# A change to a kernel

A Trainium2 kernel in raw Bass. Each change is traced through the code before it is run; then its result is given, and at the end why.

## The inputs

From the reference program:

~~~python
D_MODEL = 1024
BATCH = 1
SEQ = 1024
DEPTH = 1
RET_HEADS = 4
RET_DK = 128
RET_DV = 256
GLA_HEADS = 4
GLA_DK = 128
GLA_DV = 256
GLA_GATE_RANK = 16
GLA_GATE_NORMALIZER = 16.0
CHUNK = 128
N_BRANCHES = 2
N_EXPERTS = 16
EC_CAPACITY_FACTOR = 2
D_FF = 2816
ROPE_THETA = 10000.0
NORM_EPS = 1e-6
RET_QK = RET_HEADS * RET_DK
RET_V = RET_HEADS * RET_DV
GLA_QK = GLA_HEADS * GLA_DK
GLA_V = GLA_HEADS * GLA_DV
IN_SPLITS = (RET_QK, RET_QK, RET_V, RET_V,
             GLA_QK, GLA_QK, GLA_V, GLA_V, 2 * GLA_GATE_RANK,
             N_BRANCHES * D_MODEL)
D_IN = sum(IN_SPLITS)
kernel_name = 'hybrid_retention_gla_ec_moe_encoder'
_drawn_inputs = setup_inputs
def setup_inputs(seed: int = 0) -> dict:
    key = jax.random.key(seed)
    ks = jax.random.split(key, 24)
    L, D = DEPTH, D_MODEL
    f32 = jnp.float32
    def dense(k, shape, fan_in):
        return jax.random.normal(k, shape, f32) * fan_in ** -0.5
    def gain(k, shape):
        return 1.0 + 0.02 * jax.random.normal(k, shape, f32)
    gamma0 = 1.0 - 2.0 ** (-5.0 - np.arange(RET_HEADS))
    logit0 = jnp.asarray(np.log(gamma0) - np.log1p(-gamma0), f32)
    return {
        'x': jax.random.normal(ks[0], (BATCH, SEQ, D), f32),
        'positions': jnp.broadcast_to(jnp.arange(SEQ, dtype=jnp.int32), (BATCH, SEQ)),
        'norm_mix': gain(ks[1], (L, D)),
        'w_in': dense(ks[2], (L, D, D_IN), D),
        'ret_decay_fwd': logit0 + 0.05 * jax.random.normal(ks[3], (L, RET_HEADS), f32),
        'ret_decay_bwd': logit0 + 0.05 * jax.random.normal(ks[4], (L, RET_HEADS), f32),
        'ret_norm': gain(ks[5], (L, RET_V)),
        'gla_gate_w_fwd': dense(ks[6], (L, GLA_GATE_RANK, GLA_QK), GLA_GATE_RANK),
        'gla_gate_b_fwd': 0.1 * jax.random.normal(ks[7], (L, GLA_QK), f32),
        'gla_gate_w_bwd': dense(ks[8], (L, GLA_GATE_RANK, GLA_QK), GLA_GATE_RANK),
        'gla_gate_b_bwd': 0.1 * jax.random.normal(ks[9], (L, GLA_QK), f32),
        'gla_norm': gain(ks[10], (L, GLA_V)),
        'w_branch_ret': dense(ks[11], (L, RET_V, D), RET_V),
        'w_branch_gla': dense(ks[12], (L, GLA_V, D), GLA_V),
        'w_out': dense(ks[13], (L, D, D), D),
        'norm_ffn': gain(ks[14], (L, D)),
        'w_router': dense(ks[15], (L, D, N_EXPERTS), D),
        'w_gate': dense(ks[16], (L, N_EXPERTS, D, D_FF), D),
        'w_up': dense(ks[17], (L, N_EXPERTS, D, D_FF), D),
        'w_down': dense(ks[18], (L, N_EXPERTS, D_FF, D), D_FF),
        'norm_final': gain(ks[19], (D,)),
    }
def setup_inputs(seed=0):
    import zlib
    import numpy as np
    out = dict(_drawn_inputs(seed))
    spreads = {}
    factors = {'ret_norm': 5.868,
     'gla_gate_b_fwd': 4.179,
     'gla_gate_b_bwd': 4.279,
     'gla_norm': 6.069,
     'norm_ffn': 3.961,
     'norm_final': 2.833}
    for name, (base, spread) in spreads.items():
        noise = np.random.default_rng([zlib.crc32(name.encode()), seed]).standard_normal(out[name].shape)
        drawn = base * np.exp(spread * noise) if base else spread * noise
        out[name] = jnp.asarray(drawn.astype(out[name].dtype))
    for name, factor in factors.items():
        out[name] = (out[name] * factor).astype(out[name].dtype)
    return out
~~~

## The kernel

This version passes the check below. Parts that the changes do not touch are left out, as marked.

~~~python
import itertools
from contextlib import ExitStack
import numpy as np
import concourse.bass as bass
from concourse import mybir
ALU = mybir.AluOpType
ACT = mybir.ActivationFunctionType
F32 = mybir.dt.float32
F32R = mybir.dt.float32r
I32 = mybir.dt.int32
U32 = mybir.dt.uint32
AX_X = mybir.AxisListType.X
P = 128
SEQ = 1024
D = 1024
NT = SEQ // P
# ... lines 17 to 21 left out
EXPERTS = 16
D_FF = 2816
CAPACITY = 2 * SEQ // EXPERTS
# ... lines 25 to 37 left out
AREA_FIRST = 8 * KC * SEQ
def make_constants():
# ... lines 40 to 56 left out
    c[:, C_TOKEN:C_TOKEN + NT] = np.arange(SEQ).reshape(NT, P).T
# ... lines 58 to 84 left out
def mixer(nc, sems, x_in, res_in, x, consts, norm_mix, w_in, decay, ret_norm, positions, gate_w, gate_b, gla_norm, w_branches,
# ... lines 86 to 90 left out
    HALF = SEQ // 2
    TURNED, PAIR = 4, 2 * P
# ... lines 93 to 156 left out
    with ExitStack() as ctx:
        sb = lambda n, s, d=F32: ctx.enter_context(nc.sbuf_tensor(f"m_{n}", s, d))
        sem = lambda n: sems.enter_context(nc.semaphore(f"m_{n}"))
        psum = lambda n, s: ctx.enter_context(nc.psum_tensor(f"m_{n}", s, F32))
        store_at = nc.sbuf_base - 4 * SEQ
        low_stack = nc.alloc_sbuf_tensor_at("m_low_stack", [P, SEQ], F32R, offset=store_at)
        fwd_stack = nc.alloc_sbuf_tensor_at("m_fwd_stack", [P, HEADS * DK], F32R,
                                            offset=store_at - 4 * N_CONST + 4 * C_AHEAD)
        hT = [sb(f"hT{k}", [P, KC, SEQ], F32R) for k in range(2)]
        hT_at = nc.sbuf_base - 8 * KC * SEQ
        area = sb("area", [P, 20992])
        area_at = nc.sbuf_base - 4 * 20992
        assert area_at == hT_at + AREA_FIRST
        w_raw = [sb(f"w_raw{s}", [P, 1024]) for s in range(RAW)]
        w_part = [[sb(f"w_part{s}{k}", [P, 1024], F32R) for k in range(2)] for s in range(SLOTS)]
        lit_sb = sb("lit", [P, 4, HALF])
        lit_at = nc.sbuf_base - 4 * 4 * HALF
        stage = sb("stage", [P, 4, HALF])
        stage_at = nc.sbuf_base - 4 * 4 * HALF
        gate_raw = sb("gate_raw", [P, HEADS * DK])
        gate_stack = [fwd_stack, sb("bwd_stack", [P, HEADS * DK], F32R)]
        gate_bias = sb("gate_bias", [P, 2, HEADS])
        gains = [sb(f"gain{b}", [P, KC]) for b in range(2)]
        mix_gain = sb("mix_gain", [P, KC])
        ffn_gain = sb("ffn_gain", [P, KC])
        router = sb("router", [P, KC, EXPERTS])
        stat = sb("stat", [P, 6, NT])
        bn = sb("bn", [P, NT, 6])
        mv = sb("mv", [P, NT, 2])
        small = sb("small", [P, 4, NT])
        dec_ret = sb("dec_ret", [P, 2, HEADS])
        dec_gla = sb("dec_gla", [P, 2, NT])
        cols = sb("cols", [P, HEADS, 2])
        lg = sb("lg", [P, 2, HEADS])
        lt = sb("lt", [P, 4, 2, HEADS])
        logit = sb("logit", [P, NT, EXPERTS])
        peak = sb("peak", [P, 3, NT])
        counts = lit_sb[:, 3, 0:5 * NT].rearrange("p (t k) -> p t k", k=5)
        rank = lit_sb[:, 3, 5 * NT:6 * NT]
        proj = [psum(f"proj{b}", [P, HALF]) for b in range(2)]
        work = [psum(f"work{b}", [P, HALF]) for b in range(2)]
        out = psum("out", [P, NT, DV])
        def at(n, base, first, shape, d=F32):
            return nc.alloc_sbuf_tensor_at(f"m_{n}", shape, d, offset=base + 4 * first)
        w_part.append([at(f"w_part{SLOTS}{k}", stage_at, 1024 * k, [P, 1024], F32R) for k in range(2)])
        diag = at("diag", stage_at, 0, [P, TURNED, P])
        ones = at("ones", area_at, 5120, [P, P])
        qk_raw = at("qk_raw", area_at, 0, [P, 2, SEQ])
        swapped_sb = at("swapped", area_at, 0, [P, 4, HALF])
        curve = at("curve", area_at, 2048, [P, 2, SEQ])
        tmp = at("tmp", area_at, 4096, [P, 2, SEQ])
        qd = at("qd", area_at, 6144, [P, 2, SEQ])
        kd = at("kd", area_at, 8192, [P, 2, SEQ])
        qw = at("qw", area_at, 10240, [P, 2, SEQ])
        kw = at("kw", area_at, 12288, [P, NT, 2, DK])
        o_n = at("o_n", area_at, 12288, [P, NT, DV])
        v_sb = at("v", area_at, 14336, [P, NT, DV])
        probs_ret = at("probs_ret", area_at, 4096, [P, NT, P])
        probs_gla = at("probs_gla", area_at, 6144, [P, NT, P])
        states = at("states", area_at, 17408, [P, 2, NT - 1, DV])
        oT = [at(f"oT{k}", area_at, 16384 + 2048 * k, [P, 2, SEQ], F32R) for k in range(2)]
        rows = at("rows", area_at, 7168, [P, HEADS, 2, P])
        dists = at("dists", area_at, 9216, [P, HEADS, P])
        x_sb = at("x", area_at, 12288, [P, NT, D])
        junk = at("junk", area_at, 11264, [P, D])
        pos_i = at("pos_i", area_at, 10240, [P, SEQ], I32)
        merged = at("merged", area_at, 0, [P, KC, SEQ])
        mT = [at(f"mT{k}", area_at, 8192 * k, [P, KC, SEQ], F32R) for k in range(2)]
        gla_sum = at("gla_sum", area_at, 16384, [P, 4, HALF])
        gain_row = at("gain_row", area_at, 18432, [P, D])
# ... lines 227 to 232 stand in the diff
        w_spare = [at(f"w_spare{s}", area_at, 16384 + 1024 * s, [P, 1024]) for s in range(RAW)]
        x_t = at("x_mid", hT_at, 0, [P, NT, D])
        h2 = at("h2", hT_at, 8192, [P, 4, D])
        xT_sb = at("xT", hT_at, 12288, [P, 4, D])
        x_high = [at(f"x_high{m}", hT_at, 12288 + 2048 * m, [P, KC, 2, P], F32R) for m in range(2)]
        x_low = [at("x_low0", area_at, 16384, [P, KC, 2, P], F32R), at("x_low1", hT_at, 10240, [P, KC, 2, P], F32R)]
        shares = at("shares", lit_at, HALF, [P, 2, PAIR])
        fold = at("fold", lit_at, 2 * HALF, [P, EXPERTS])
        router_stack = at("router_stack", lit_at, 2 * HALF + EXPERTS, [P, KC, 2 * EXPERTS], F32R)
        RANKS = 2 * RANK
        COPIES = P // RANKS
        ident = cst[:, C_IDENT:C_IDENT + P]
        const_in = sem("const_in")
        gain_in = sem("gain_in")
        ones_ready = sem("ones_ready")
        small_in = sem("small_in")
        table_in = sem("table_in")
        gate_in = sem("gate_in")
        w_loaded = [sem(f"w_loaded{s}") for s in range(RAW)]
        w_high = sem("w_high")
        second_high = sem("second_high")
        w_split = sem("w_split")
        x_squared = sem("x_squared")
        x_meaned = sem("x_meaned")
        x_rooted = sem("x_rooted")
        x_normed = sem("x_normed")
        h_high = sem("h_high")
        proj_done = sem("proj_done")
        proj_taken = [sem(f"proj_taken{b}") for b in range(2)]
        work_done = sem("work_done")
        work_taken = [sem(f"work_taken{b}") for b in range(2)]
        v_done = sem("v_done")
        v_taken = sem("v_taken")
        swapped = sem("swapped")
        roped = sem("roped")
        q_weighted = sem("q_weighted")
        z_read = sem("z_read")
        decay_logs = sem("decay_logs")
        diff_done = sem("diff_done")
        exp_done = sem("exp_done")
        keys_weighted = sem("keys_weighted")
        out_done = sem("out_done")
        squares_done = sem("squares_done")
        rooted = sem("rooted")
        out_normed = sem("out_normed")
        o_high = sem("o_high")
        lit_used = sem("lit_used")
        lit_ready = sem("lit_ready")
        summed = [sem(f"summed{s}") for s in range(4)]
        r_in = [sem(f"r_in{j}") for j in range(KC)]
        g_in = [sem(f"g_in{s}") for s in range(4)]
        gated = sem("gated")
        m_high = sem("m_high")
        m_split = sem("m_split")
        angles_done = sem("angles_done")
# ... lines 288 to 297 left out
        mid_squared = sem("mid_squared")
# ... lines 299 to 310 left out
        counted = sem("counted")
# ... lines 312 to 319 left out
        row = out[:, 0:4, :].rearrange("p a e -> p (a e)")
        first_list = proj[1][:, 256:256 + P]
        LATE, COUNTS_AHEAD = NT - 2, 22
        def ahead_of(t):
            return ahead[t // 4][:, t % 4, :]
        def late_sum(t):
            return proj[1][:, 128:128 + P] if t == LATE else out[:, NT - 2, 0:P]
# ... lines 327 to 374 left out
        def raw_block(n, copies):
# ... lines 376 to 378 left out
            return a.rearrange("p (c n) -> p c n", c=KC).unsqueeze(2).to_broadcast([P, KC, copies, RANKS])
# ... lines 380 to 392 left out
        def _(sp):
# ... lines 394 to 434 left out
            sp.dma_start(pos_i[:], positions.to_broadcast([P, SEQ])).then_inc(table_in, 16)
            for k in range(2):
                sp.dma_start(lg[:, k, :], decay[k].to_broadcast([P, HEADS])).then_inc(table_in, 16)
# ... lines 438 to 447 left out
            for t in range(NT):
                sp.wait_ge(mid_taken, NT + t + 1)
                sp.dma_start(x_mid[t * P:(t + 1) * P, :], x_t[:, t, :]).then_inc(x_stored, 16)
                for k in range(OPENING):
                    if t == (6, 6, 7)[k]:
                        sp.wait_ge(x_stored, 16 * 7)
                        sp.wait_ge(mid_squared, NT + 2 * (k + 1))
# ... lines 455 to 460 left out
        def _(pool):
# ... lines 462 to 498 left out
            for u in range(16):
# ... lines 500 to 504 left out
                if u == 3:
                    pool.dma_start(gain_row[:], norm_ffn.to_broadcast([P, D])).then_inc(row_in, 16)
# ... lines 507 to 520 left out
        def _(act):
            chain = Chain(act, act_chain)
            split = itertools.chain((0,), itertools.count(2))
            def split_high():
# ... lines 525 to 527 left out
                nc.scalar.activation(part_block(n, 0, COPIES - 1), raw_block(n, COPIES - 1), ACT.Copy).then_inc(w_high, 1)
            def square(t):
# ... lines 530 to 532 left out
                nc.scalar.activation(junk[:], x_sb[:, t, :], ACT.Square, accum_out=stat[:, 0, t:t + 1]
# ... lines 534 to 538 left out
            def h_high_of(m):
                for kc in range(KC):
                    u = ("N", 0, 4 * m + kc // 2)
                    wait_work(act, u)
                    at = (kc % 2) * PAIR
                    nc.scalar.activation(hT[0][:, kc, m * PAIR:(m + 1) * PAIR], work_bank(u)[:, at:at + PAIR], ACT.Copy,
                                         scale=mix_gain[:, kc:kc + 1]).then_inc(h_high, 1)
            def take_first_qk(i):
# ... lines 547 to 551 left out
                nc.scalar.activation(swapped_sb[0:h0, 2 * w + half, :], proj_bank(u)[h0:DK, :], ACT.Copy, scale=scale)
                nc.scalar.activation(swapped_sb[h0:DK, 2 * w + half, :], proj_bank(u)[0:h0, :], ACT.Copy, scale=scale
                                     ).then_inc(swapped, 1)
                proj_took(nc.scalar.activation((qd, kd)[w][:, 0, at], proj_bank(u)[:], ACT.Copy, scale=scale), u)
            def take_qk(hd, i):
# ... lines 557 to 561 left out
                if is_ret(hd):
                    act.wait_ge(roped, 4 * (hd - 1) + i + 1)
                    h0 = DK // 2
                    nc.scalar.activation(swapped_sb[0:h0, i, :], proj_bank(u)[h0:DK, :], ACT.Copy, scale=scale)
                    nc.scalar.activation(swapped_sb[h0:DK, i, :], proj_bank(u)[0:h0, :], ACT.Copy, scale=scale
                                         ).then_inc(swapped, 1)
                else:
# ... lines 569 to 572 left out
                    proj_took(nc.scalar.activation(qk_raw[:, w, at], proj_bank(u)[:], ACT.Copy, scale=scale), u)
            def take_rank(half):
                u = ("L", 0, half)
                wait_proj(act, u)
                nc.scalar.activation(low_stack[:, half * HALF:(half + 1) * HALF], proj_bank(u)[:], ACT.Copy
                                     ).then_inc(low_high, 1)
            def take_v(hd, m):
# ... lines 580 to 582 left out
                nc.scalar.activation(v_sb[:, 2 * m:2 * m + 2, :], out[:, 2 * m:2 * m + 2, :], ACT.Copy
                                     ).then_inc(v_taken, 1)
            def take_sum(hd, i):
# ... lines 586 to 589 left out
                proj_took(nc.scalar.activation(stage[:, n % 4], proj_bank(u)[:], ACT.Copy), u)
            def light(u):
# ... lines 592 to 595 left out
                proj_took(nc.scalar.activation(lit_sb[:, n % 4], proj_bank(u)[:], ACT.Silu if u[0] == "C" else
                                               ACT.Sigmoid), u)
            def high_of_flip(hd, i):
# ... lines 599 to 601 left out
                nc.scalar.activation(oT[0][:, i // 2, at], lit_sb[:, n % 4], ACT.Copy).then_inc(o_high, 1)
            def take_keys(hd):
                for i in range(2):
# ... lines 605 to 607 left out
                    for k in range(2):
                        ins = nc.scalar.activation(kw[:, 4 * i:4 * i + 4, k, :], src, ACT.Copy,
# ... lines 610 to 757 left out
            def high_of_merged(i):
                act.wait_ge(gated, i + 1)
                at = slice((i % 2) * HALF, (i % 2) * HALF + HALF)
                nc.scalar.activation(mT[0][:, i // 2, at], gla_sum[:, i % 4], ACT.Copy).then_inc(m_high, 1)
# ... lines 762 to 768 left out
            def square_mid(t, c):
                act.wait_ge(mid_taken, NT * c + t + 1)
                if c or t:
                    act.wait_ge(mid_squared, NT * c + t)
                nc.scalar.activation(lit_sb[:, 0], x_t[:, t, c * HALF:(c + 1) * HALF], ACT.Square,
                                     accum_out=stat[:, c, t:t + 1]).then_inc(mid_squared, 1)
            def copy_x(t, c):
                u = ("X", t, c)
                wait_work(act, u)
                if t < 4:
                    nc.scalar.activation(x_high[t // 2][:, 4 * c:4 * c + 4, t % 2, :],
                                         work_bank(u)[:].rearrange("p (k n) -> p k n", n=P), ACT.Copy
                                         ).then_inc(m_high, 1)
                    return
                if c == 0:
                    act.wait_ge(routed, t - 3)
                work_took(nc.scalar.activation(xT_sb[:, t % 4, c * HALF:(c + 1) * HALF], work_bank(u)[:], ACT.Copy), u)
            def take_shares(m):
                act.wait_ge(routed, 2 * (m + 1))
                nc.scalar.activation(shares[0:2 * EXPERTS, m, :], proj[1][0:2 * EXPERTS, m * PAIR:(m + 1) * PAIR], ACT.Copy
                                     ).then_inc(m_high, 1)
            def root_mid(g):
                act.wait_ge(mid_meaned, g + 1)
                at = slice(*MID_GROUPS[g])
                nc.scalar.activation(stat[:, 2, at], stat[:, 3, at], ACT.Sqrt).then_inc(mid_rooted, 1)
            for _ in range(4):
                split_high()
            square_mid(0, 0)
            square_mid(1, 0)
            split_high()
            for t in range(2):
                copy_x(t, 0)
                square_mid(2 + t, 0)
            for _ in range(4):
                split_high()
            for t in range(4, NT):
                square_mid(t, 0)
            def exp_of(part):
                act.wait_ge(shifted, part + 1)
                nc.scalar.activation(logit[:, SOFT[part], :], logit[:, SOFT[part], :], ACT.Exp).then_inc(exped, 1)
            for t in range(NT - 1):
                if t in (2, 4):
                    take_shares(t // 2 - 1)
                square_mid(t, 1)
                for g, (_, end) in enumerate(MID_GROUPS):
                    if end == t + 1:
                        root_mid(g)
                if t == 4:
                    exp_of(0)
                    nc.scalar.activation(small[:, 2, 0:1], cst[:, C_ONE:C_ONE + 1], ACT.Sqrt)
                if t == NT - 2:
                    exp_of(1)
                copy_x(t, 1)
                if t + 2 < NT:
                    copy_x(t + 2, 0)
            nc.scalar.activation(small[:, 1, 0:1], cst[:, C_ONE:C_ONE + 1], ACT.Sqrt)
            square_mid(NT - 1, 1)
            copy_x(NT - 1, 1)
            root_mid(len(MID_GROUPS) - 1)
            nc.scalar.activation(small[:, 0, 0:1], cst[:, C_ONE:C_ONE + 1], ACT.Exp)
            exp_of(2)
            act.wait_ge(h_stored[(NT - 1) % 4], 16)
            nc.scalar.activation(h2[:, (NT - 1) % 4], x_t[:, NT - 1, :], ACT.Copy, scale=stat[:, 4, NT - 1:NT]
                                 ).then_inc(row_scaled, 1)
            act.wait_ge(affinity_cleared, 1)
            for b in range(2):
# ... lines 835 to 840 stand in the diff
            split = itertools.count()
            def split_low():
                n = next(split)
                if n == 1:
                    dve.wait_ge(second_high, 1)
                else:
                    dve.wait_ge(w_high, max(n, 1))
                nc.vector.tensor_tensor(part_block(n, 1, 1), raw_block(n, 1), part_block(n, 0, 1), ALU.subtract
                                        ).then_inc(w_split, 1)
            def root_of_x(g):
                at = slice(*GROUPS[g])
                dve.wait_ge(x_squared, GROUPS[g][1])
                nc.vector.tensor_scalar(stat[:, 3, at], stat[:, 0, at], 1.0 / D, EPS, ALU.mult, ALU.add
                                        ).then_inc(x_meaned, 1)
                dve.wait_ge(x_rooted, g + 1)
                inverse_root(nc, chain, stat[:, 2, at], stat[:, 1, at], stat[:, 3, at], stat[:, 4, at])
            def scale_x(t):
                if t < TURNED:
                    to, of = diag[:, t, :], ident
                else:
                    to = of = x_sb[:, t, :]
                nc.vector.tensor_scalar(to, of, stat[:, 2, t:t + 1], None, ALU.mult).then_inc(x_normed, 1)
            def h_low_of(m):
                for kc in range(KC):
                    u = ("N", 0, 4 * m + kc // 2)
                    dve.wait_ge(h_high, 8 * m + 2 * (kc // 2) + 2)
                    at, of = (slice(None), kc, slice(m * PAIR, (m + 1) * PAIR)), (kc % 2) * PAIR
                    ins = nc.vector.scalar_tensor_tensor(out=hT[1][at], in0=work_bank(u)[:, of:of + PAIR],
                                                         scalar=mix_gain[:, kc:kc + 1], in1=hT[0][at],
                                                         op0=ALU.mult, op1=ALU.subtract)
                    if kc % 2:
                        work_took(ins, u)
            def rope_first(w):
                dst = (qd, kd)[w][:, 0, :]
                other = swapped_sb[:, 2 * w:2 * w + 2, :].rearrange("p a n -> p (a n)")
                for half in range(2):
                    wait_proj_taken(dve, ("A", 0, qk_order(0).index((w, half))))
                nc.vector.tensor_tensor(dst, dst, curve[:, 0, :], ALU.mult)
                chain.link(nc.vector.tensor_tensor(other, other, curve[:, 1, :], ALU.mult))
                nc.vector.tensor_tensor(dst, dst, other, ALU.add).then_inc(roped, 2)
            def rope(hd, i):
                u = ("A", hd, i)
                w, half = qk_order(hd)[i]
                at = slice(half * HALF, half * HALF + HALF)
                dst = (qd, kd)[w][:, 0, at]
                dve.wait_ge(swapped, 4 * hd + i + 1)
                proj_took(nc.vector.scalar_tensor_tensor(out=dst, in0=proj_bank(u)[:], scalar=1.0 if w else QK_SCALE,
                                                         in1=curve[:, 0, at], op0=ALU.mult, op1=ALU.mult), u)
                chain.link(nc.vector.tensor_tensor(swapped_sb[:, i, :], swapped_sb[:, i, :], curve[:, 1, at], ALU.mult))
                wait_proj_taken(dve, u)
                nc.vector.tensor_tensor(dst, dst, swapped_sb[:, i, :], ALU.add).then_inc(roped, 1)
            def step_state(hd, i):
                u = ("S", hd, i)
                wait_work(dve, u)
                src, back = work_bank(u), NT - 2 - i
# ... lines 896 to 907 left out
            def take_scores(hd, part):
                if is_ret(hd):
                    if part == 0:
                        for i in range(2):
                            u = ("Q", hd, i)
                            wait_work(dve, u)
                            work_took(nc.vector.tensor_tensor(probs_of(hd)[:, 4 * i:4 * i + 4, :],
                                                              work_bank(u)[:].rearrange("p (n i) -> p n i", i=P),
                                                              dists[:, hd:hd + 1, :].to_broadcast([P, 4, P]), ALU.mult
                                                              ), u)
                    return
                for i in (2 * part, 2 * part + 1):
# ... lines 920 to 922 left out
                    for k, c in enumerate((C_UPTO, C_AFTER)):
                        mask = cst[:, c:c + P].bitcast(U32).unsqueeze(1).to_broadcast([P, 2, P])
# ... lines 925 to 942 left out
            def sum_gate(k):
                one = cst[:, C_ONE:C_ONE + 1].to_broadcast([P, P])
# ... lines 945 to 950 left out
            def middle(k):
                chain.wait()
                mid = P // 2 if k == 0 else P // 2 - 1
                nc.vector.tensor_tensor(diff(k), cum(k), cum(k)[:, :, mid:mid + 1].to_broadcast([P, NT, P]),
                                        ALU.subtract).then_inc(diff_done, 1)
            def weigh_near(hd, k):
                dve.wait_ge(exp_done, 4 * (hd - HEADS) + k + 1)
                last = P - 1 if k == 0 else 0
                nc.vector.tensor_tensor(diff(k), cum(k)[:, :, last:last + 1].to_broadcast([P, NT, P]), cum(k),
# ... lines 960 to 966 left out
            def weigh_rows(hd):
# ... lines 968 to 970 left out
                for k in range(2):
                    ins = nc.vector.tensor_tensor(qw[:, k, :].rearrange("p (n i) -> p n i", i=P),
                                                  qd[:, 0, :].rearrange("p (n i) -> p n i", i=P),
                                                  rows[:, hd:hd + 1, k, :].to_broadcast([P, NT, P]), ALU.mult)
# ... lines 975 to 1003 left out
            def gate_flip(hd, i):
# ... lines 1005 to 1010 left out
                work_took(nc.vector.scalar_tensor_tensor(out=lit_sb[:, n % 4], in0=work_bank(u)[:],
                                                         scalar=gain[:, k:k + 1], in1=lit_sb[:, n % 4], op0=ALU.mult,
                                                         op1=ALU.mult), u)
            def low_of_flip(hd, i):
# ... lines 1015 to 1017 left out
                nc.vector.tensor_tensor(oT[1][:, i // 2, at], lit_sb[:, n % 4], oT[0][:, i // 2, at], ALU.subtract
                                        ).then_inc(lit_used, 1)
            def gate_ret(i):
# ... lines 1021 to 1025 left out
                nc.vector.tensor_tensor(merged[at], merged[at], lit_sb[:, n % 4], ALU.mult).then_inc(lit_used, 1)
            def gate_gla(i):
# ... lines 1028 to 1032 left out
                nc.vector.tensor_tensor(gla_sum[:, i % 4], gla_sum[:, i % 4], lit_sb[:, n % 4], ALU.mult
# ... lines 1034 to 1036 left out
            def low_of_merged(i):
                at = (slice(None), i // 2, slice((i % 2) * HALF, (i % 2) * HALF + HALF))
                dve.wait_ge(m_high, i + 1)
# ... lines 1040 to 1057 left out
            def bound_angles():
                chain.link(nc.vector.tensor_scalar(cosine, ang, np.pi / 2, None, ALU.add))
                chain.link(nc.vector.tensor_scalar(over, cosine, np.pi, -2 * np.pi, ALU.is_gt, ALU.mult))
# ... lines 1061 to 1125 left out
            for hd in range(HD):
# ... lines 1127 to 1152 left out
                else:
                    dve.wait_ge(small_in, 96)
                    nc.vector.tensor_tensor(router[:], router[:],
                                            ffn_gain[:].unsqueeze(2).to_broadcast([P, KC, EXPERTS]), ALU.mult
# ... lines 1157 to 1221 left out
            def low_of_x(t, c):
                dve.wait_ge(m_high, next(x_lows))
# ... lines 1224 to 1227 left out
            def root_of(g):
                first, end = MID_GROUPS[g]
                at = slice(first, end)
                dve.wait_ge(mid_squared, NT + end)
# ... lines 1232 to 1245 left out
            for _ in range(3):
                split_low()
            for i in range(4):
                take_mid(0, i)
            for _ in range(2):
                split_low()
            for i, splits in enumerate((1, 1, 1, 0)):
                for _ in range(splits):
                    split_low()
                take_mid(1, i)
            split_low()
            dve.wait_ge(w_split, len(blocks))
            for t in range(2):
                low_of_x(t, 0)
            wait_work(dve, ("Z", HD - 1, 3))
            nc.vector.memset(affinity, 0.0).then_inc(affinity_cleared, 1)
            dve.wait_ge(row_in, 32)
            wide = lambda a, n: a.unsqueeze(2).to_broadcast([P, n, EXPERTS])
            def scale_logits(t, n):
                src = logit_bank(t)[:, logit_at(t):logit_at(t) + n * EXPERTS].rearrange("p (t e) -> p t e", e=EXPERTS)
                chain.link(nc.vector.tensor_tensor(logit[:, t:t + n, :], src, wide(stat[:, 4, t:t + n], n), ALU.mult))
            def shift_logits(part):
                at, n = SOFT[part], SOFT[part].stop - SOFT[part].start
                chain.link(nc.vector.tensor_reduce(peak[:, 0, at], logit[:, at, :], AX_X, ALU.max))
                nc.vector.tensor_tensor(logit[:, at, :], logit[:, at, :], wide(peak[:, 0, at], n), ALU.subtract
                                        ).then_inc(shifted, 1)
            def share_of_sum(part):
                at, n = SOFT[part], SOFT[part].stop - SOFT[part].start
                dve.wait_ge(exped, part + 1)
                chain.link(nc.vector.tensor_reduce(peak[:, 1, at], logit[:, at, :], AX_X, ALU.add))
                chain.link(nc.vector.reciprocal(peak[:, 2, at], peak[:, 1, at]))
                nc.vector.tensor_tensor(logit[:, at, :], logit[:, at, :], wide(peak[:, 2, at], n), ALU.mult
                                        ).then_inc(softmaxed, 1)
            steps = itertools.count(1)
            def count(t, first, end, op, slot, mask=None):
                n = next(steps)
                if n > 2:
                    dve.wait_ge(counted, n - 2)
                to = seen[n % 2][:, 0:end - first]
                if mask is None:
                    ins = nc.vector.tensor_scalar(to, row[:, first:end], logit[:, t, 0:1], 0.0, op, ALU.add,
                                                  accum_out=counts[:, t, slot:slot + 1])
                else:
                    ins = nc.vector.scalar_tensor_tensor(out=to, in0=row[:, first:end], scalar=logit[:, t, 0:1], in1=mask,
                                                         op0=op, op1=ALU.mult, accum_out=counts[:, t, slot:slot + 1])
                ins.then_inc(counted, 1)
            def count_own(t):
                count(t, t * P, (t + 1) * P, ALU.is_equal, 2, cst[:, C_AFTER:C_AFTER + P])
            def count_middle(t):
                count(t, HALF, LATE * P, ALU.is_gt, 3)
            def count_pair():
                count(4, HALF, LATE * P, ALU.is_gt, 0)
                count(5, 5 * P, LATE * P, ALU.is_gt, 0)
                count(5, HALF, 5 * P, ALU.is_ge, 3)
            def count_late(t):
# ... lines 1301 to 1306 stand in the diff
                    count(t, 0, t * P, ALU.is_ge, 1)
                count_own(t)
            dve.wait_ge(router_ready, 1)
            nc.vector.tensor_copy(router_stack[:, :, 0:EXPERTS], router[:]).then_inc(router_ready, 1)
            dve.wait_ge(router_ready, 2)
            nc.vector.tensor_tensor(router_stack[:, :, EXPERTS:2 * EXPERTS], router[:], router_stack[:, :, 0:EXPERTS],
                                    ALU.subtract).then_inc(router_ready, 1)
            nc.vector.tensor_tensor(fold[0:2 * EXPERTS, :], cst[0:2 * EXPERTS, C_IDENT:C_IDENT + EXPERTS],
                                    cst[0:2 * EXPERTS, C_IDENT + EXPERTS:C_IDENT + 2 * EXPERTS], ALU.add
                                    ).then_inc(router_ready, 1)
            for t in range(NT):
                for u in (((), ((0, 1), (2, 0)), ((1, 1), (3, 0)), ((2, 1),), ((3, 1),)) + ((),) * 3)[t]:
                    low_of_x(*u)
                take_mid(2, t)
                if t == NT - 1:
                    count_middle(3)
                    count_own(4)
                if t == 4:
                    chain.link(nc.vector.memset(counts, 0.0))
                    for t2 in (LATE, LATE + 1):
                        chain.mark(nc.vector.memset(counts[:, t2, 3:4], float(P * t2)))
                    chain.mark(nc.vector.tensor_copy(ones_pair[:], cst[:, C_ONE:C_ONE + 1].to_broadcast([P, 2])))
                    nc.vector.tensor_copy(pairs[:, :, 0], cst[:, C_TOKEN:C_TOKEN + NT])
                    nc.vector.tensor_copy(pairs[:, :, 3], cst[:, C_ONE:C_ONE + 1].to_broadcast([P, NT]))
                    for t2 in range(2, 4):
                        norm_mid(t2)
                    dve.wait_ge(routed, 5)
                    scale_logits(0, 4)
                    shift_logits(0)
                    share_of_sum(0)
                    dve.wait_ge(softmaxed, 1)
                    dve.wait_ge(rows_turned, 1)
                    for t2 in range(2):
                        count_early(t2)
                if t == NT - 2:
                    dve.wait_ge(routed, NT - 1)
                    scale_logits(4, 2)
                    shift_logits(1)
                for g, (first, end) in enumerate(MID_GROUPS):
                    if end == t + 1:
                        root_of(g)
                        if t == NT - 2:
                            share_of_sum(1)
                        for t2 in range(first, end):
                            if t2 < NT - 1 and end != 4:
                                norm_mid(t2)
                if t == 5:
                    for t2 in range(2, 4):
                        count_early(t2)
                if t == NT - 2:
                    dve.wait_ge(softmaxed, 2)
                    for t2 in range(4, 6):
                        count(t2, 0, HALF, ALU.is_ge, 1)
                    dve.wait_ge(rows_turned, 2)
                    for t2 in range(3):
                        count_middle(t2)
            for t in (NT - 2, NT - 1):
                dve.wait_ge(routed, t + 2)
                scale_logits(t, 1)
            shift_logits(2)
            count_own(5)
            share_of_sum(2)
            dve.wait_ge(softmaxed, 3)
# ... lines 1370 to 1376 stand in the diff
                count_own(t)
            dve.wait_ge(late_summed, 1)
# ... lines 1379 to 1384 stand in the diff
                                        rank[:, t:t + 4].unsqueeze(2).to_broadcast([P, 4, P]), ALU.is_equal
                                        ).then_inc(placed, 1)
            dve.wait_ge(listed, 1)
            nc.vector.tensor_copy(first_token[:], first_list[:, 0:1]).then_inc(first_listed, 1)
            chain.link(nc.vector.tensor_copy(first_weight[:], first_list[:, 1:2]))
            nc.vector.tensor_tensor(first_weight[:], first_weight[:], first_list[:, 2:3], ALU.add)
        @block.tensor
        def _(pe):
            def part(b):
                pe.wait_ge(w_split, nth_block[b] + 1)
                return w_part[slot_of[nth_block[b]]]
            def begin_proj(u):
                n = nth_unit[u]
                if n >= 2:
                    pe.wait_ge(proj_taken[n % 2], n // 2)
                return proj[n % 2]
            def begin_work(u):
                n, behind = nth_work[u], 6 if u[0] == "N" else 2
                if n >= behind:
                    pe.wait_ge(work_taken[n % 2], (n - behind) // 2 + 1)
                return work_bank(u)
            def turn_block(t, kc):
                u = ("N", 0, 4 * (t // 2) + kc // 2)
                dst = begin_work(u) if t % 2 == 0 and kc % 2 == 0 else work_bank(u)
                at = (kc % 2) * PAIR + (t % 2) * P
                x_of = x_sb[:, t, kc * P:(kc + 1) * P]
                if t < TURNED:
                    last = nc.tensor.matmul(dst[:, at:at + P], x_of, diag[:, t, :], start=True, stop=True)
                else:
                    last = nc.tensor.transpose(dst[:, at:at + P], x_of, ident)
                if t % 2 and kc % 2:
                    last.then_inc(work_done, 1)
            def turn_pair(m):
                if m == 0:
                    for t in range(2):
                        pe.wait_ge(x_normed, t + 1)
                        for kc in range(KC):
                            turn_block(t, kc)
                    return
                pe.wait_ge(x_normed, 2 * m + 2)
                for kc in range(0, KC, 2):
                    for t in (2 * m, 2 * m + 1):
                        turn_block(t, kc)
                        turn_block(t, kc + 1)
            def project(u, b, half):
                w, dst = part(b), begin_proj(u)
                product(nc, dst[:], w, hT, lambda a, kc: a[:, kc * P:(kc + 1) * P],
                        lambda a, kc: a[:, kc, half * HALF:(half + 1) * HALF]).then_inc(proj_done, 1)
            def project_pair(i, m):
                u, at = ("A", 0, i), (m % 2) * PAIR
                w = part(("A", 0, qk_order(0)[i][0]))
                dst = proj_bank(u) if m % 2 else begin_proj(u)
                for kc in range(KC):
                    if kc % 2 == 0:
                        wait_work_taken(pe, ("N", 0, 4 * m + kc // 2))
                    for wi, hi in ((0, 0), (0, 1), (1, 0)):
                        last = nc.tensor.matmul(dst[:, at:at + PAIR], w[wi][:, kc * P:(kc + 1) * P],
                                                hT[hi][:, kc, m * PAIR:(m + 1) * PAIR],
# ... lines 1443 to 1445 left out
            def project_first():
                b = [("A", 0, qk_order(0)[i][0]) for i in range(2)]
                w, dst = [w_part[slot_of[nth_block[n]]] for n in b], [begin_proj(("A", 0, i)) for i in range(2)]
                def term(i, wi, hi, kc, start=False, stop=False):
                    return nc.tensor.matmul(dst[i][:, 0:PAIR], w[i][wi][:, kc * P:(kc + 1) * P], hT[hi][:, kc, 0:PAIR],
# ... lines 1451 to 1676 left out
            def route(t, c):
# ... lines 1678 to 1680 left out
                copies = 1 if t < LATE else P // EXPERTS
                for kc in range(4 * c, 4 * c + 4):
                    last = nc.tensor.matmul(logit_bank(t)[:, logit_at(t):logit_at(t) + copies * EXPERTS],
                                            xT_sb[:, t % 4, kc * P:(kc + 1) * P],
                                            router[:, kc, :].unsqueeze(1).to_broadcast([P, copies, EXPERTS]),
# ... lines 1686 to 1688 left out
            def route_pair(m):
# ... lines 1690 to 1692 left out
                for kc in range(KC):
# ... lines 1694 to 1696 left out
                    for x in (x_high, x_low):
                        last = nc.tensor.matmul(proj[1][0:2 * EXPERTS, m * PAIR:(m + 1) * PAIR], router_stack[:, kc, :],
# ... lines 1699 to 1701 left out
            def turn_back():
                pe.wait_ge(m_high, 26)
# ... lines 1704 to 1710 left out
            def turn_row(tiles):
                for t in tiles:
                    last = nc.tensor.transpose(row[:, t * P:(t + 1) * P], logit[:, t, 0:1].to_broadcast([P, P]), ident)
# ... lines 1714 to 1720 left out
            for t in range(NT):
                for kb in range(4):
# ... lines 1723 to 1725 left out
                    if t and kb == 2:
# ... lines 1727 to 1734 left out
                        if t == NT - 1:
                            pe.wait_ge(softmaxed, 2)
                            turn_row(range(4, LATE))
# ... lines 1738 to 1742 left out
            def turn_shares(b, tiles):
                for t in tiles:
                    c = t - 4 * b
                    last = nc.tensor.transpose(work_bank(("T", 0, b))[0:EXPERTS, c * P:(c + 1) * P], logit[:, t, :], ident)
# ... lines 1747 to 1758 left out
            turn_row(range(LATE, NT))
            turn_shares(1, range(4, NT)).then_inc(work_done, 1)
            for t in range(LATE + 1):
                pe.wait_ge(counted, COUNTS_AHEAD + t + 1)
                for late in range(max(LATE, t + 1), NT):
                    last = nc.tensor.matmul(late_sum(late), ahead_of(t)[:, (late - LATE) * P:(late - LATE + 1) * P],
                                            ones_pair[:, 0:1].to_broadcast([P, P]), start=t == 0, stop=t == late - 1)
                if t < LATE:
# ... lines 1767 to 1769 left out
            for t in range(NT):
                pe.wait_ge(placed, t // 4 + 1)
                last = nc.tensor.matmul(first_list, places[:, t, :], pairs[:, t, :].unsqueeze(1).to_broadcast([P, P // 4, 4]),
# ... lines 1773 to 1783 left out
        at, found = 0, []
# ... lines 1785 to 1811 left out
def experts(nc, sems, x_in, res_in, mid_stored, affinity, store, cst, x_mid, h_mid, first_token, first_weight, gathered, opening, xg, raw_in,
# ... lines 1813 to 1841 left out
    with ExitStack() as ctx:
        sb = lambda n, s, d=F32: ctx.enter_context(nc.sbuf_tensor(f"e_{n}", s, d))
# ... lines 1844 to 1857 left out
        ROWS_NORMED, PIECES = NT + 1, 3
# ... lines 1859 to 1870 left out
        left = [early_sb[r][0:ROWS, 0:SEQ // 2] for r in range(2)]
# ... lines 1872 to 1884 left out
        EARLY = len(early)
        FIXED, LATE = EARLY, ROWS_NORMED - 1
        OWN = ROWS_NORMED
        END_GROUPS = ((0, EARLY), (EARLY, LATE), (LATE, ROWS_NORMED))
# ... lines 1889 to 1902 left out
        def x_tile(n):
            return early[n % EARLY][:] if n < LATE else raw[(UNITS - RAW) % RAW][:, 0:D]
# ... lines 1905 to 1954 left out
        def _(sp):
# ... lines 1956 to 1960 left out
            def body(e, last):
# ... lines 1962 to 1969 left out
                if last:
                    sp.wait_ge(w_split, splits_to(LAST, UNITS - RAW))
                    sp.dma_start(x_tile(LATE), x_mid[rows_of(LATE), :]).then_inc(x_in[NT - 1], 16)
            loop(sp, body)
            sp.wait_ge(rows_stored, 16 * (FIXED + 1))
            sp.wait_ge(normed, LATE + 1)
            sp.dma_start(out[0, rows_of(LATE), :], x_tile(LATE)).then_inc(out_stored, 16)
            sp.wait_ge(out_stored, 16)
        @block.gpsimd
        def _(pool):
# ... lines 1980 to 1995 left out
            pool.dma_start(gain_row[:], norm_final.unsqueeze(0).to_broadcast([P, D])).then_inc(gain_in, 16)
            def body(e, last):
                if last:
# ... lines 1999 to 2001 left out
                    for n in range(FIXED + 1, LATE):
# ... lines 2003 to 2011 left out
                    for n in range(FIXED + 1, LATE):
# ... lines 2013 to 2035 left out
            pool.wait_ge(rows_stored, 16 * LATE)
# ... lines 2037 to 2040 left out
            pool.wait_ge(rows_stored, 16 * LATE + 16)
        @block.scalar
        def _(act):
            act.sem_inc(y_taken, 1)
            act.sem_inc(silu_done, 1)
            def split_high(e, k):
# ... lines 2047 to 2050 left out
                nc.scalar.activation(part[k % PARTS][0][:, 0:size(k)], raw[k % RAW][:, 0:size(k)], ACT.Copy
                                     ).then_inc(aid_high if aided(e, k) else w_high, 1)
            def x_part(e, u):
                act.wait_ge(x_turned, 2 * e + u + 1)
                nc.scalar.activation(xgT[0][:, 4 * u:4 * u + 4, :], turn[u][:], ACT.Copy).then_inc(x_high, 1)
            split_high(0, AIDED[0])
            for u in range(2):
                act.wait_ge(x_turned, u + 1)
                nc.scalar.activation(xT_full[:, 4 * u:4 * u + 4, :], turn[u][:], ACT.Copy).then_inc(x_full, 1)
            for u in range(2):
                x_part(0, u)
            def square_rows(n):
                if n < LATE:
# ... lines 2064 to 2068 left out
                nc.scalar.activation(squares[:], x_tile(n), ACT.Square, accum_out=stat[:, 0, n:n + 1]
                                     ).then_inc(squared, 1)
            def square_own(piece):
# ... lines 2072 to 2074 left out
                nc.scalar.activation(squares[:, 0:b - a], xg[:, a:b], ACT.Square,
                                     accum_out=stat[:, 0, OWN + piece:OWN + piece + 1]).then_inc(squared, 1)
# ... lines 2077 to 2080 left out
            def body(e, last):
                for p in range(UNITS):
                    for i in range(TILES):
# ... lines 2084 to 2087 left out
                        if p == turned_at(e, i):
                            for g in range(GROUPS):
                                n = group_blocks(i, g)
                                act.wait_ge(act_turned, GROUPS * (TILES * e + i) + g + 1)
                                nc.scalar.activation(actT[i % 2][0][:, 4 * g:4 * g + n, :], turn[g][:, 0:n, :],
                                                     ACT.Copy).then_inc(act_high, 1)
# ... lines 2094 to 2102 left out
                    if native(e, 0) and k == PAIR_AT:
                        act.wait_ge(chosen, 1)
                        nc.scalar.activation(pair[0:SECOND, 0, :], top[0:SECOND, :], ACT.Copy)
                        nc.scalar.activation(pair[SECOND:ROWS, 0, :], top[SECOND:ROWS, ::-1], ACT.Copy).then_inc(chosen, 1)
# ... lines 2107 to 2112 left out
                if last:
                    square_rows(LATE)
# ... lines 2115 to 2125 left out
                nc.scalar.activation(y_sb[:].rearrange("p (h n) -> p h n", h=2), y_ps[:], ACT.Copy,
# ... lines 2127 to 2129 left out
        def _(dve):
# ... lines 2131 to 2171 left out
            def join_lists():
                dve.wait_ge(lists_turned, 1)
                high, low = y_ps[:, 0, 0:EXPERTS], y_ps[:, 0, SECOND:ROWS]
                chain.mark(nc.vector.tensor_scalar(token_f[:], y_ps[:, 1, SECOND:ROWS], float(SEQ // 2), None, ALU.add))
# ... lines 2176 to 2265 left out
            norm_row(LATE)
# ... lines 2267 to 2415 left out
def build_encoder(nc, x, positions, consts, norm_mix, w_in, decay_fwd, decay_bwd, ret_norm, gate_w_fwd, gate_b_fwd,
# ... lines 2417 to 2419 left out
    sums = (dram("ret_sum", (KC, P, SEQ)), dram("gla_sum", (KC, P, SEQ)))
    x_mid, h_mid = dram("x_mid", (SEQ, D)), dram("h_mid", (SEQ, D))
    with ExitStack() as sems, nc.sbuf_tensor("first_token", [P, 1], U32) as first_token, \
            nc.sbuf_tensor("first_weight", [P, 1], F32) as first_weight, nc.sbuf_tensor("cst", [P, N_CONST], F32) as cst, \
            nc.sbuf_tensor("store", [P, SEQ], F32) as store:
        x_in = [sems.enter_context(nc.semaphore(f"x_in{t}")) for t in range(NT)]
        res_in = [sems.enter_context(nc.semaphore(f"res_in{t}")) for t in range(NT)]
        affinity = store[0:32 + EXPERTS, 0:SEQ // 2]
# ... lines 2428 to 2442 left out
def kernel(**inputs):
# ... lines 2444 to 2454 left out
    out = nc.dram_tensor("out_dram", (1, SEQ, D), F32, kind="ExternalOutput").ap()
# ... lines 2456 to 2458 left out
~~~

## The check

Each version is built for the chip and then run in the instruction-level simulator with its race detector on. The run must end, and the outputs must be finite and agree with the reference within bounds. A version can fail by a data race, a semaphore race, a deadlock, NaN or inf, wrong values, a read of memory that it has not written, or a refusal by the build. The simulator fills memory that was never written with NaN and refuses most reads of bytes that still belong to an earlier tile.

## Change 1, to the kernel above

~~~diff
--- before.py
+++ after.py
@@ -227,6 +227,7 @@
         seen = [at(f"seen{k}", area_at, 17408 + HALF * k, [P, HALF]) for k in range(2)]
         ahead = [at("ahead0", area_at, 16384, [P, 4, PAIR], F32R), at("ahead1", lit_at, HALF, [P, 4, PAIR], F32R)]
         ones_pair = at("ones_pair", lit_at, 3 * HALF + 8 * NT, [P, 2], F32R)
+        early_ahead = at("early_ahead", area_at, 16384, [P, 4, PAIR])
         pairs = at("pairs", lit_at, 3 * HALF + 9 * NT, [P, NT, 4], F32R)
         places = at("places", area_at, 17408, [P, NT, P], F32R)
         ramp = at("ramp", area_at, XG_FIRST + D, [P, P])
@@ -835,6 +836,13 @@
                 u = ("T", 0, b)
                 wait_work(act, u)
                 nc.scalar.activation(affinity[32 * b:32 * b + EXPERTS, :], work_bank(u)[0:EXPERTS, :], ACT.Copy)
+            act.wait_ge(counted, COUNTS_AHEAD + 4)
+            act.wait_ge(mid_squared, 2 * NT)
+            for t in range(4):
+                if t > 1:
+                    act.wait_ge(m_high, 26 + t - 1)
+                nc.scalar.activation(lit_sb[:, 0, (t % 2) * PAIR:(t % 2 + 1) * PAIR], early_ahead[:, t, :], ACT.Copy,
+                                     accum_out=counts[:, t, 4:5]).then_inc(m_high, 1)
         @block.vector
         def _(dve):
             chain = Chain(dve, dve_chain)
@@ -1301,6 +1309,9 @@
                 own = max(t - LATE, 0) * P
                 nc.vector.tensor_scalar(ahead_of(t)[:, own:PAIR], row[:, LATE * P + own:SEQ], logit[:, t, 0:1], 0.0, ALU.is_gt,
                                         ALU.add, accum_out=counts[:, t, 4:5]).then_inc(counted, 1)
+            def compare_late():
+                nc.vector.tensor_tensor(ahead[0][:], row[:, LATE * P:SEQ].unsqueeze(1).to_broadcast([P, 4, PAIR]),
+                                        logit[:, 0:4, 0:1].to_broadcast([P, 4, PAIR]), ALU.is_gt).then_inc(counted, 4)
             def count_early(t):
                 count(t, t * P, HALF, ALU.is_gt, 0)
                 if t:
@@ -1370,7 +1381,8 @@
             chain.link(nc.vector.tensor_copy(pairs[:, :, 1], logit[:, :, 0]))
             nc.vector.tensor_tensor(pairs[:, :, 2], logit[:, :, 0], pairs[:, :, 1], ALU.subtract)
             dve.wait_ge(rows_turned, 3)
-            for t in range(NT):
+            compare_late()
+            for t in range(4, NT):
                 count_late(t)
             steps = itertools.count(COUNTS_AHEAD + NT + 1)
             for t in range(LATE, NT):
@@ -1379,6 +1391,7 @@
             for t in range(LATE, NT):
                 chain.link(nc.vector.tensor_tensor(counts[:, t, 3:4], counts[:, t, 3:4], late_sum(t)[:, 0:1], ALU.subtract))
             dve.wait_ge(counted, COUNTS_AHEAD + NT + 2)
+            dve.wait_ge(m_high, 30)
             chain.link(nc.vector.tensor_reduce(rank, counts, AX_X, ALU.add))
             for t in range(0, NT, 4):
                 nc.vector.tensor_tensor(places[:, t:t + 4, :], ramp[:].unsqueeze(1).to_broadcast([P, 4, P]),
~~~

### Trace

1. The diff, hunk by hunk.
 - New view `early_ahead`, at `area_at` + 16384 words, [P, 4, PAIR], F32: the same bytes as `ahead[0]` (F32R).
 - ACT tail: after the two affinity copies, waits `counted` >= COUNTS_AHEAD + 4 = 26 and `mid_squared` >= 16, then four ACT copies from `early_ahead[:, t]` to `lit_sb[:, 0, half]`, accumulating into `counts[:, t, 4:5]`, each incrementing `m_high`.
 - DVE: new `compare_late()`, one tensor_tensor over [P, 4, 256], incrementing `counted` by 4.
 - DVE: `compare_late()` replaces `count_late(0..3)`; the loop now covers 4..7.
 - DVE: `wait_ge(m_high, 30)` before the reduce of `counts` into `rank`.

2. Operands of `compare_late`. `row` is `out[:, 0:4, :]` flattened: 4 × 256 = 1024 fp32 of PSUM, two banks. `row[:, 768:1024]` is [P, 256]; unsqueeze and broadcast give [P, 4, 256]. `logit[:, 0:4, 0:1]` is [P, 4, 1], broadcast along the last dimension, SBUF. Only one input is in PSUM, which the PSUM page of the Trainium skill permits. The output is `ahead[0][:]`, [P, 4, 256] F32R in SBUF. Results 0 or 1 are exact in any rounding. The orientation matches `count_late`: row > own logit. For t < 4, `own = max(t - 6, 0) * P` = 0, so the full 256 columns were written before too. Values are identical.

3. Count of `counted`. Count steps before the late ones: middle(3), own(4) at t = 7; early(0), early(1) at t = 4; and so on. early(t) makes one count for t = 0; for t > 0 it likely makes two more or three, as `if t:` is followed by a hidden or shown line, then `count_own`. The printed kernel shows `count(t, t * P, HALF, is_gt, 0)`, `if t:`, `count(t, 0, t * P, is_ge, 1)`, `count_own(t)`: 2 + 3 × 3 = 11. Then count(4), count(5): 2; middle 0..2: 3; middle(3), own(4): 2; own(5): 1. That sums to 19. `count_pair` has three counts; 19 + 3 = 22 = COUNTS_AHEAD. Its call would be in the unprinted stretch before the late part or elsewhere in the DVE tail. The total agrees with the constant.

4. PE consumer. `for t in range(LATE + 1)`: waits `counted` >= 22 + t + 1. Formerly 23 meant count_late(0) complete. Now the single instruction takes 22 to 26 at its completion, so 23..26 are all met with all four slices written. Then count_late(4) gives 27, through count_late(7) at 30. PE's t = 4 wait of 27 and t = 6 wait of 29 hold. `steps = itertools.count(COUNTS_AHEAD + NT + 1)` = 31, so the late count waits 29 and 30 and the final wait is 32 = 22 + 8 + 2. The numbers hold. Could an earlier count complete after `compare_late`, so that 26 arrives from other increments? The maximum before it is 22, and reaching 23 requires the +4; reaching 26 with the +4 requires all 22 earlier ones. After it, count_late(4) could add 1; DVE is strict FIFO, and the earlier code already relied on consecutive late counts in order. A wait of 26 needs 22 + 4, or 21 + 4 + 1, which a FIFO engine excludes.

5. A semaphore increment of 4 by a compute instruction. The passing code has `roped` incremented by 2 from DVE. No fault follows.

6. Who used bytes 16384..17408 of area before. `ahead[0]` occupies them in both versions; `x_low[0]` at 16384 size KC*2*P = 2048 words also spans them, and `seen` begins at 17408. `x_low[0]` is read by `route_pair(0)`, long finished: DVE waits `routed` for all tiles and `rows_turned` >= 3 before the write. The write instant is the same as count_late(0)'s. Later occupants: `places` from 17408 does not overlap 16384..17407. `w_spare[0]` covers 16384..17407 and `w_spare` use follows the weight stage of earlier phases. The opening loads of the experts (`OPENING`) land in raw positions; those gates are left out, but the formulas by which they are waited appear at `t == 6, 6, 7`, so a load into these bytes then would already destroy `ahead[0]`. The ACT read is later than PE's read possibly, though; whoever overwrites `ahead[0]` after the PE use must come after `late_summed` or the mixer end. The block end joins all engines.

7. ACT reads as F32 bytes written under `ahead0` as F32R. Is this a read of another tile's data? The program aliases freely through `alloc_sbuf_tensor_at`, such as `diag`/`stage`, and `counts` under `lit_sb`; written bytes are what count. The wait on `counted` 26 orders the read after the write. Same-bytes reads by PE and ACT do not conflict.

8. Destination `lit_sb[:, 0, 0:256]` and `[256:512]`: 512 words at `lit_at` + 0..511. Other views of `lit`: `ahead[1]` and `shares` at HALF = 512 onward, `ahead[1]` 1024 words to 1535; `fold` at 1024 to 1039; `router_stack` at 1040 to 1040 + 256 = 1296; `counts` at 1536..1575; `rank` 1576..1583; `rank` ends at 6·8 = 48, `ones_pair` at 1536 + 64, `pairs` at 1536 + 72. None reach 0..511. `square_mid` writes `lit_sb[:, 0]`, all ACT: `mid_squared` >= 16 closes that write-after-write, 2·NT = 16 squares. Reuse by t = 2, of t = 0's half: wait `m_high` >= 27; t = 3: wait 28.

9. `m_high` baseline. Consumers use 26 for `turn_back`. Increments: high_of_merged i = 0..15 gives 16 (2 halves × 8 kc); copy_x for t < 4, c in 0, 1: 8; take_shares: 2. Total 26. ACT's new copies push it to 27..30. Waits elsewhere: `turn_back` waits 26, `low_of_merged` waits i + 1, at most 16, `low_of_x` waits from `x_lows`, none above 26 by total. t = 2: wait 27 means copy 0 done; t = 3: 28 means copy 1 done. The final 30 is all four. No wait at 26 or less can be met early by the new increments, since they follow in ACT order all 26.

10. `accum_out` target: `counts[:, t, 4:5]` for t = 0..3. Does the ACT accumulation overwrite or add? `square_mid` and `count_late` use the same form; the previous content is 0.0 from the memset at t == 4. Either reading gives the sum of 256 flags. The memset of `counts` happened on DVE with `chain.link` before the counts; ACT's wait on `counted` 26 follows on DVE, so ordered. Neighbouring words: count writes to slots 0..3, late ones to `counts[:, 4.., 4]`, and `counts[:, t, 3]` for t >= 6; distinct 4-byte words. The final reduce waits `m_high` 30 as well as `counted` 32.

11. Deadlock question. ACT's new wait needs DVE's `compare_late`, which needs `rows_turned` 3, which needs PE's `turn_row(range(LATE, NT))` after `softmaxed` 3. ACT's own earlier duties, exp_of(2), row_scaled and the affinity copies wait `work_done` of turn_shares. PE issues `turn_shares(1)` before waiting on `counted` 23. Does anything wait on ACT after its affinity copies? Nothing printed before `m_high` 30, and DVE reaches it after `late_summed`, from PE alone. No cycle.

12. PSUM banks. `compare_late` reads the bank of `row` columns 512..1023, as the late counts did. PE writes late sums only after `compare_late` completes, since the first waits for `counted` >= 23: `proj[1]` for LATE, and `out[:, 6, 0:128]` in a different bank (slot 6 lies in bank 3 of `out`). ACT reads `work` banks only. After `turn_row`, nothing writes `row`. Previously each count_late followed `rows_turned` 3; the same gate precedes `compare_late`.

13. DVE same-engine hazards: `logit` was finalised with `softmaxed` 3 waited. The unprinted `count` steps' `seen` are at 17408 onward, disjoint. `places`' overlap with `seen` is governed by the waits on `counted`, at 32, which still holds. ACT's activation table: Copy is in every set.

14. Forecast. The riskiest access is the cross-engine accumulation into `counts[:, t, 4:5]`, closed by `act.wait_ge(counted, COUNTS_AHEAD + 4)` ahead and `dve.wait_ge(m_high, 30)` behind. Left over is only the unprinted builder behaviour on the broadcasts. The version is expected to pass.

Verdict before the run: it passes the check (chance of passing: 85 in 100).

### Result

The version read memory that it had not written, or went out of bounds.

~~~text
RuntimeError: Attempt to read data for sbuf tensor m_early_ahead_89 (id: 82) accessed memory that's potentially conflicting with
  - m_ahead0_86 (line 200, 
~~~

## Trying a fix

The message, cut after "line 200,", refuses a read through `m_early_ahead_89` (id 82) because its bytes potentially conflict with `m_ahead0_86`. Counting the printed lines puts 200 at the `return` in helper `at`, through which both views are made; 86 and 89 match `ahead0`, `ahead1`, `ones_pair`, `early_ahead` in order. `compare_late` writes `ahead[0][:]`, area words 16384 to 17407, and ACT then reads those words through `early_ahead[:, t, :]`, a separate tensor that nothing writes. The wait on `counted` orders the accesses but does not change which tensor the bytes belong to, so step 7 dismissed it wrongly. The ACT read of `early_ahead[:, t, :]` set it off. The repair must read through the writing tensor. Writing through `early_ahead` instead would move the fault to PE, which reads `ahead_of(t)`. `counts` is a slice of `lit_sb` and has no such slip.

~~~diff
--- before.py
+++ after.py
@@ -228,5 +228,4 @@
         ahead = [at("ahead0", area_at, 16384, [P, 4, PAIR], F32R), at("ahead1", lit_at, HALF, [P, 4, PAIR], F32R)]
         ones_pair = at("ones_pair", lit_at, 3 * HALF + 8 * NT, [P, 2], F32R)
-        early_ahead = at("early_ahead", area_at, 16384, [P, 4, PAIR])
         pairs = at("pairs", lit_at, 3 * HALF + 9 * NT, [P, NT, 4], F32R)
         places = at("places", area_at, 17408, [P, NT, P], F32R)
@@ -842,5 +841,5 @@
                 if t > 1:
                     act.wait_ge(m_high, 26 + t - 1)
-                nc.scalar.activation(lit_sb[:, 0, (t % 2) * PAIR:(t % 2 + 1) * PAIR], early_ahead[:, t, :], ACT.Copy,
+                nc.scalar.activation(lit_sb[:, 0, (t % 2) * PAIR:(t % 2 + 1) * PAIR], ahead_of(t), ACT.Copy,
                                      accum_out=counts[:, t, 4:5]).then_inc(m_high, 1)
         @block.vector
~~~

For t below 4, `ahead_of(t)` is `ahead[0][:, t, :]`, so ACT reads the tensor that `compare_late` wrote and PE also reads. No count, address or wait changes. The new risk is an F32R input to an ACT copy; DVE already reads F32R in `h_low_of`, and flags of 0 and 1 are exact. A fault after the first ACT read, in `accum_out` or the `m_high` waits, may still be hidden, but those orders hold on recount. Chance of passing: 86 in 100.

The patched version passed the check.

The pass confirms that reading through `ahead_of(t)` ends the refusal and that no second fault shows in this check; the patched version was not run on a chip. The patch adds no order and gives up only the extra view, so the change keeps its full aim. By address and value the program does the same as before: the check is satisfied by the right tensor, and no race is cured.

## Why change 1 failed

The stated check gives the rule: most reads of bytes that still belong to an earlier tile, made through another allocation laid over them, are refused. Before the change `count_late` wrote these flags through `ahead_of(t)` and the PE read them through the same tensor.

On a chip the same bytes hold 0.0 or 1.0 at the same address and 4-byte width, and `act.wait_ge(counted, COUNTS_AHEAD + 4)` orders write before read. By the code only the checker objects (not run on a chip).

The trace in hindsight. Step 7 asked the right question and closed it with "written bytes are what count", an assumption about the checker that the stated check contradicts. Its precedent of `diag` over `stage` does not help either: `diag` is written under its own name by `scale_x` before the PE reads it. Its other example, `counts`, is no overlaid allocation but a slice of `lit_sb`. A search for a writer of `early_ahead` finds none, which decides the case before the run. Step 14 is wrong for the same reason: the refused read was left over, not only the builder's behaviour on the broadcasts.

Step 3 reached the right constant on a guess. The printed calls give 11 + 2 + 3 + 2 + 1 = 19. It added 3 for `count_pair`, which no printed line calls. Its remark that early(t) makes one count for t = 0 is false: with `count_own` there are two, as its own sum has it. The better support for `COUNTS_AHEAD` = 22 is that the starting kernel passes: with 19 and the eight late counts `counted` would stop at 27, short of the PE's wait for 29. The patched version keeps the constant and passes too.

Step 11 misstates two waits without harm to its conclusion: `exp_of(2)` waits for `shifted` and the scaling of the last row for `h_stored`, and of the three duties it lists only the affinity copies wait for the turned shares.

To carry over. When a change adds a second `alloc_sbuf_tensor_at` view over live data, look for a write to the bytes read, through that same allocation or a slice of it, before the first read of them. A correct semaphore and an equal address do not satisfy this checker.
